# A change to a kernel

A Trainium2 kernel in raw Bass for eight cores. Each change is traced through the code before it is run; then its result is given, and at the end why.

## The inputs

From the reference program:

~~~python
D_MODEL = 1024
BATCH = 1
SEQ = 1024
DEPTH = 1
N_POOL_GROUPS = 4
POOL_WINDOWS = (2, 4, 8, 16)
D_POOL = D_MODEL // 2
POOL_GROUP_DIM = D_POOL // N_POOL_GROUPS
HEAD_DIM = 64
D_ATTN = D_MODEL - D_POOL
N_HEADS = D_ATTN // HEAD_DIM
D_MIX = D_POOL + D_ATTN
D_IN = D_POOL + 3 * D_ATTN
D_FF = ((8 * D_MODEL // 3 + 255) // 256) * 256
CONV_WIDTH = 3
Q_BLOCK = 128
N_MOD = 6
EPS = 1e-6
kernel_name = "hybrid_pool_stickbreaking_convffn_adaln"
_drawn_inputs = setup_inputs
def setup_inputs(seed: int = 0) -> dict:
    key = jax.random.key(seed)
    ks = jax.random.split(key, 20)
    f32 = jnp.float32
    n = lambda k, shape, s: jax.random.normal(k, shape, f32) * s
    return {
        "x": n(ks[0], (BATCH, SEQ, D_MODEL), 1.0),
        "c": n(ks[1], (BATCH, D_MODEL), 1.0),
        "ada_w": n(ks[2], (DEPTH, D_MODEL, N_MOD * D_MODEL), 0.5 * D_MODEL ** -0.5),
        "ada_b": n(ks[3], (DEPTH, N_MOD * D_MODEL), 0.02),
        "norm1_g": 1.0 + n(ks[4], (DEPTH, D_MODEL), 0.05),
        "w_in": n(ks[5], (DEPTH, D_MODEL, D_IN), D_MODEL ** -0.5),
        "pool_w": n(ks[6], (DEPTH, N_POOL_GROUPS, POOL_GROUP_DIM, POOL_GROUP_DIM), POOL_GROUP_DIM ** -0.5),
        "pool_b": n(ks[7], (DEPTH, N_POOL_GROUPS, POOL_GROUP_DIM), 0.02),
        "pool_scale": 1.0 + n(ks[8], (DEPTH, D_POOL), 0.1),
        "q_norm_g": 1.0 + n(ks[9], (DEPTH, HEAD_DIM), 0.05),
        "k_norm_g": 1.0 + n(ks[10], (DEPTH, HEAD_DIM), 0.05),
        "attn_out_g": 1.0 + n(ks[11], (DEPTH, N_HEADS, HEAD_DIM), 0.05),
        "w_out": n(ks[12], (DEPTH, D_MIX, D_MODEL), D_MIX ** -0.5),
        "norm2_g": 1.0 + n(ks[13], (DEPTH, D_MODEL), 0.05),
        "w_up": n(ks[14], (DEPTH, D_MODEL, 2 * D_FF), D_MODEL ** -0.5),
        "conv_w": n(ks[15], (DEPTH, CONV_WIDTH, 2 * D_FF), CONV_WIDTH ** -0.5),
        "conv_b": n(ks[16], (DEPTH, 2 * D_FF), 0.02),
        "w_down": n(ks[17], (DEPTH, D_FF, D_MODEL), D_FF ** -0.5),
    }
def setup_inputs(seed=0):
    import zlib
    import numpy as np
    out = dict(_drawn_inputs(seed))
    spreads = {}
    factors = {'norm1_g': 3.821,
     'pool_b': 8.0,
     'pool_scale': 3.098,
     'q_norm_g': 8.0,
     'k_norm_g': 8.0,
     'attn_out_g': 5.294,
     'norm2_g': 3.852,
     'conv_b': 8.0}
    for name, (base, spread) in spreads.items():
        noise = np.random.default_rng([zlib.crc32(name.encode()), seed]).standard_normal(out[name].shape)
        drawn = base * np.exp(spread * noise) if base else spread * noise
        out[name] = __import__('jax').numpy.asarray(drawn.astype(out[name].dtype))
    for name, factor in factors.items():
        out[name] = (out[name] * factor).astype(out[name].dtype)
    return out
~~~

## The kernel

This version passes the check below. Parts that the changes do not touch are left out, as marked.

~~~python
from contextlib import ExitStack
import numpy as np
import concourse.bass as bass
from concourse import mybir
F32 = mybir.dt.float32
F32R = mybir.dt.float32r
BF16 = mybir.dt.bfloat16
ALU = mybir.AluOpType
ACT = mybir.ActivationFunctionType
AXIS = mybir.AxisListType
P = 128
CORES = 8
S = 1024
D = 1024
KT = D // P
DP = 512
GROUPS = 4
POOL_WINDOWS = (2, 4, 8, 16)
HEADS, HD = 8, 64
PAIRS = HEADS * HD // P
DFF = 2816
FT = DFF // P
NB = S // P
CONV_HALO = 2
HALO = 18
Q = P + CONV_HALO
OWN = P + HALO
QOFF = HALO - CONV_HALO
EPS = 1e-6
MASKED = -1e30
CH = 1024
HALF = 512
UNIT_HEADS = ((0, 3), (3, 6), (6, 8))
UNIT_COLS = tuple((a * Q, b * Q) for a, b in UNIT_HEADS)
NU = len(UNIT_HEADS)
# ... lines 36 to 43 left out
KBUFS = 5
# ... lines 45 to 49 left out
POOL_IN = 1
DOWN_LAG = 2
SUMS_IN = ((16, 17, 18, 19), (20, 21, 22, 23), (24, 25, 26, 27), (28, 29, 30, 31), (32, 33, 34, 35), (36, 37, 38, 39), (), ())
# ... lines 53 to 61 stand in the diff
    for name, n in fields:
        cols[name] = slice(end, end + n)
        end += n
    return cols, end
FIRST_COL, FIRST_END = columns_of(FIRST)
PAR_COL, PAR_END = columns_of(PAR)
TAB_COL, TAB_END = columns_of(TAB)
# ... lines 69 to 87 left out
def hybrid_layer(nc, w, cb, xb, xr, xo, first, par, tab, tab2, g2b, pw, out):
    with ExitStack() as ctx:
# ... lines 90 to 98 left out
        def new(name, shape, dt=F32):
            n = 4 if dt != BF16 else 2
            for d in shape[1:]:
                n *= d
# ... lines 103 to 109 stand in the diff
        mod_sum = new("mod_sum", [P, 5 * KT])
        modc = new("modc", [P, 5 * KT])
        gain = new("gain", [P, 2 * KT])
        qk_gain = new("qk_gain", [P, 1])
        x_own = new("x_own", [P, KT, OWN])
        ring = [new(f"ring{j}", [P, CH]) for j in range(RING0)]
# ... lines 116 to 118 left out
        ring += [at(f"ring{RING0 + j}", [P, CH], F32, kv_at + 4 * CH * j) for j in range(RING1)]
        x_at = take(2 * XBUFS * KT * P * 4)
        x_buf = lambda name, j, shape, dt, off=0: at(name, shape, dt, x_at + 4 * KT * P * j + off)
        x_hi = [x_buf(f"x_hi{b}", X_HOME[b][0], [P, KT, P], F32R) for b in range(NB)]
# ... lines 123 to 130 left out
        shift_b = new("shift_b", [P, 2 * HALF])
        q_pad = new("q_pad", [P, HEADS, Q])
# ... lines 133 to 139 left out
        ksum, krstd = new("ksum", [P, HEADS]), new("krstd", [P, HEADS])
        shift_sum = [at("shift_sum_k", [P, HALF], F32, k_at), at("shift_sum_v", [P, HALF], F32, kT_at + HALF * 4)]
        rstd_own = at("rstd_own", [P, OWN], F32, kT_at + HALF * 4)
        tab2_sb = at("tables2", [P, TAB2_END], F32, kn_at + HALF * 4)
# ... lines 144 to 151 stand in the diff
        qsq = at("qsq", [P, PAIRS * Q], F32, z_at)
        wpool, gate2_b = x_buf("wpool", 0, [P, GROUPS, P], F32), x_buf("gate2_b", 2, [P, D], F32)
        acc = [x_buf(f"gate2_acc{j}", 3, [P, 2, 256], F32, 2048 * j) for j in range(2)]
        osq = x_buf("osq", XBUFS + 4, [P, PAIRS * Q], F32)
        x2T, h2 = zbuf("x2T", 0), zbuf("h2", 1)
        sq2 = zbuf("sq2", 2)
# ... lines 158 to 166 left out
        ps = ctx.enter_context(nc.psum_tensor("ps", [P, 8, 512], F32))
        KP, VP, KTB, Z0, O0 = 0, 1, 2, 3, 6
        def c_(name, a=0, b=None):
            t, sl = ((par_sb, PAR_COL[name]) if name in PAR_COL else (tab_sb, TAB_COL[name]) if name in TAB_COL else
                     (first_sb, FIRST_COL[name]))
# ... lines 172 to 178 stand in the diff
        s_par, s_avg, s_tab, s_tab2 = sem("params_in"), sem("head_average_in"), sem("tables_in"), sem("copied_tables_in")
        s_xo, s_g2b, s_pw, s_out = (sem("x_own_in"), sem("gate2_bias_in"), sem("pool_weights_in"), sem("rows_stored"))
        s_ring = [sem(f"ring_in{j}") for j in range(len(ring))]
        s_fill, s_setup = sem("fills_done"), sem("constants_ready")
# ... lines 183 to 197 left out
        s_k, s_v, s_kev, s_vev = sem("k_in_psum"), sem("v_in_psum"), sem("k_rows_ready"), sem("v_rows_ready")
        s_kraw, s_vraw = sem("k_raw_out_of_psum"), sem("v_raw_out_of_psum")
        s_ksq, s_ksum, s_krstd, s_kn = sem("k_squared"), sem("k_square_sums"), sem("k_rstd"), sem("k_normed")
# ... lines 201 to 208 stand in the diff
        s_proj, s_x2, s_sq2, s_ms2, s_rstd2, s_h2a, s_h2 = (
            sem("out_proj_in_psum"), sem("x2_ready"), sem("x2_squared"), sem("x2_mean_squares"), sem("x2_rstd"),
# ... lines 211 to 241 left out
        def released(chunk):
# ... lines 243 to 249 left out
            return (({"xr": s_xsq, "ada": s_adasum, "down": s_wdlo, "out": s_proj, "gate": s_gate,
# ... lines 251 to 258 left out
        def uc(g):
            return slice(*UNIT_COLS[g])
# ... lines 261 to 266 stand in the diff
            return ps[:, (Z0 + 2, VP, O0, O0 + 1, KP)[b], :] if b < EARLY else unit_ps("k", b)
        def v_ps(b):
# ... lines 269 to 273 left out
        def quarter(j):
            return slice(256 * j, 256 * j + 256)
        def residual(engine, j):
            cols = quarter(j)
            return engine.tensor_tensor(out_rows[:, cols], out_rows[:, cols], x2_rows[:, cols], ALU.add)
# ... lines 279 to 289 left out
        def _(sp):
            sp.dma_start(c_row[:, :], cb).then_inc(s_cb, 16)
            n_w = 0
            for chunk in STREAM:
                j = slot_of[chunk]
                if chunk == ("out", OUT_FIRST):
                    sp.wait_ge(s_k, NB)
                    sp.wait_ge(s_v, NB)
                if prev_in[chunk] is not None:
                    for done in released(prev_in[chunk]):
                        sp.wait_ge(*done)
                if chunk[0] == "u":
                    sp.wait_ge(s_v, chunk[1] + 1)
                if chunk[0] in ROWS_IN:
                    src = xb[chunk[1] - 1] if chunk[0] == "x" else xr[chunk[1]]
# ... lines 305 to 307 left out
                sp.dma_start(ring[j][:, :], src).then_inc(s_ring[j], 16)
                if chunk == ("ada", 0):
                    sp.dma_start(par_sb[:, :], par).then_inc(s_par, 16)
                if chunk == ("wk", 0):
                    sp.dma_start(first_sb[:, :], first).then_inc(s_first, 16)
                if chunk == ("x", 2):
                    sp.dma_start(x_own[:, :, :], xo).then_inc(s_xo, 16)
# ... lines 315 to 323 stand in the diff
                    sp.dma_start(gate2_b[:, :], g2b).then_inc(s_g2b, 16)
            for j in range(QUARTERS):
                cols = quarter(j)
                sp.wait_ge(s_rows[j], 1)
                sp.dma_start(out[:, cols], out_rows[:, cols]).then_inc(s_out, 16)
            sp.wait_ge(s_out, 16 * QUARTERS)
        @block.gpsimd
        def _(pool):
            g_ = nc.gpsimd
            g_.memset(zeros_b[:, :], 0.0).then_inc(s_fill, 1)
            g_.memset(ones[:, :], 1.0).then_inc(s_fill, 1)
            g_.memset(q_pad[:, :, :], 0.0).then_inc(s_fill, 1)
# ... lines 336 to 340 left out
            def pooling():
                u, a, b = u_cols, win_a, win_b
                pool.wait_ge(s_ucols, 2)
                pool.wait_ge(s_tab, 16)
# ... lines 345 to 352 left out
                for win, g0 in ((a, 0), (b, 1)):
                    chained(g_.tensor_tensor(win[:, g0::2, QOFF:], win[:, g0::2, QOFF:], inv[:, g0::2, :], ALU.mult))
                    g_.tensor_tensor(u[:, g0::2, QOFF:], win[:, g0::2, QOFF:], u[:, g0::2, QOFF:],
                                     ALU.subtract).then_inc(s_pooled, 1)
            def gate2_sums(j):
                a, summed = acc[j % 2], GATE2_STEPS * j
                both = flat(a[:, :, :])
                for half in range(2):
                    chunk = ("gate2", 2 * j + half)
                    pool.wait_ge(*arrived(chunk))
                    blocks = raw(chunk).rearrange("p (k n) -> p k n", k=4)
# ... lines 364 to 386 left out
        def _(act):
            a_ = nc.scalar
# ... lines 389 to 410 left out
            def own_rstd():
                act.wait_ge(s_ms, 1)
                a_.activation(rstd_own[:, :], ps[:, KTB, 0:OWN], ACT.Ln, bias=EPS, scale=1.0 / D).then_inc(s_msread, 1)
                act.wait_ge(s_msread, 1)
                a_.activation(rstd_own[:, :], rstd_own[:, :], ACT.Exp, scale=-0.5).then_inc(s_rstd, 1)
# ... lines 416 to 421 left out
            def row_rstd(b):
                act.wait_ge(*arrived(("xr", b)))
                a_.activation(raw(("xr", b)), raw(("xr", b)), ACT.Square, accum_out=xss[:, b:b + 1]).then_inc(s_xsq, 1)
                act.wait_ge(s_xsq, b + 1)
                a_.activation(rstd_x[:, b:b + 1], xss[:, b:b + 1], ACT.Ln, bias=EPS, scale=1.0 / D).then_inc(s_rstdln, 1)
                act.wait_ge(s_rstdln, b + 1)
                a_.activation(rstd_x[:, b:b + 1], rstd_x[:, b:b + 1], ACT.Exp, scale=-0.5).then_inc(s_rstdx, 1)
            def shift_row(half):
                act.wait_ge(s_shps, half + 1)
                a_.activation(shift_b[:, HALF * half:HALF * half + HALF], ps[:, KTB, :], ACT.Identity).then_inc(s_shb, 1)
            def query_squares():
                act.wait_ge(s_qk, KT)
                for bank, n, lo in ((Z0, 3 * Q, 0), (Z0 + 1, Q, 3 * Q)):
                    a_.activation(qsq[:, lo:lo + n], ps[:, bank, 0:n], ACT.Square).then_inc(s_qsq, 1)
            def query_rstd():
                for j, (bank, n, lo) in enumerate(((Z0 + 2, 3 * Q, 0), (KTB, Q, 3 * Q))):
                    act.wait_ge(s_qms, j + 1)
                    a_.activation(qsq[:, lo:lo + n], ps[:, bank, 0:n], ACT.Ln, bias=EPS).then_inc(s_qrstd, 1)
                act.wait_ge(s_qrstd, 2)
                a_.activation(qsq[:, :], qsq[:, :], ACT.Exp, scale=-0.5).then_inc(s_qrstd, 1)
            def pooled_input(j, bank, a, b):
                act.wait_ge(s_used, (3, 4)[j])
                a_.activation(u_cols[:, a:b, :], ps[:, bank, 0:(b - a) * OWN].rearrange("p (g t) -> p g t", t=OWN),
                              ACT.Identity).then_inc(s_ucols, 1)
            def key_raw(b):
                act.wait_ge(s_k, K_NTH[b])
                a_.activation(k_rows[b][:, :], k_ps(b), ACT.Identity).then_inc(s_kraw, 1)
            def value_raw(b):
                act.wait_ge(s_v, b + 1)
                a_.activation(v_rows[b][:, :], v_ps(b), ACT.Identity).then_inc(s_vraw, 1)
# ... lines 452 to 458 stand in the diff
            def key_rstd(b):
                act.wait_ge(s_ksum, b + 1)
                if b:
                    act.wait_ge(s_kn, b)
                a_.activation(krstd[:, :], ksum[:, :], ACT.Ln, bias=EPS, scale=1.0 / HD).then_inc(s_krstd, 1)
                act.wait_ge(s_krstd, 2 * b + 1)
                a_.activation(krstd[:, :], krstd[:, :], ACT.Exp, scale=-0.5).then_inc(s_krstd, 1)
            def key_cols(b):
                act.wait_ge(s_kturn, b + 1)
                if b >= 2:
                    act.wait_ge(s_z, NU * (b - 1))
                a_.activation(kT[b % 2][:, :], ps[:, KTB, :], ACT.Identity).then_inc(s_kT, 1)
            def softlog(b):
                for g in range(NU):
                    act.wait_ge(s_z, NU * b + g + 1)
# ... lines 474 to 479 stand in the diff
                        a_.activation(soft[:, uc(g)], soft[:, uc(g)], ACT.Exp, scale=-1.0).then_inc(s_exp, 1)
                    if g:
                        act.wait_ge(s_exp, NU * b + g)
                        a_.activation(soft[:, uc(g - 1)], soft[:, uc(g - 1)], ACT.Ln, bias=1.0).then_inc(s_ln, 1)
            def weights(b):
                for g in range(NU):
                    act.wait_ge(s_e, NU * b + g + 1)
# ... lines 487 to 497 stand in the diff
            x_high(0)
            wk_high(1)
# ... lines 500 to 533 left out
            for b in range(NB):
# ... lines 535 to 538 left out
                if b + 1 < NB:
                    key_cols(b + 1)
                if 0 < b < 6:
                    key_squares(b + 2)
                    key_rstd(b + 2)
# ... lines 544 to 551 stand in the diff
                    key_rstd(2)
                    row_rstd(3)
                    row_rstd(4)
# ... lines 555 to 562 left out
            act.wait_ge(s_av, NB)
            for j in range(2):
                a_.activation(osq[:, 2 * Q * j:2 * Q * j + 2 * Q], ps[:, O0 + j, 0:2 * Q], ACT.Square).then_inc(s_osq, 1)
            for j in range(2):
                act.wait_ge(s_oms, j + 1)
                sl = osq[:, 2 * Q * j:2 * Q * j + 2 * Q]
                a_.activation(sl, ps[:, Z0 + j, 0:2 * Q], ACT.Ln, bias=EPS).then_inc(s_orstd, 1)
                act.wait_ge(s_orstd, 2 * j + 1)
                a_.activation(sl, sl, ACT.Exp, scale=-0.5).then_inc(s_orstd, 1)
            for m in range(KT):
                act.wait_ge(s_x2, m + 1)
                a_.activation(sq2[:, Q * m:Q * m + Q], x2T[:, Q * m:Q * m + Q], ACT.Square).then_inc(s_sq2, 1)
            act.wait_ge(s_ms2, 1)
            a_.activation(rstd2[:, :], ps[:, Z0 + 2, 0:Q], ACT.Ln, bias=EPS, scale=1.0 / D).then_inc(s_rstd2, 1)
            act.wait_ge(s_rstd2, 1)
            a_.activation(rstd2[:, :], rstd2[:, :], ACT.Exp, scale=-0.5).then_inc(s_rstd2, 1)
            act.preload_act_table_set("silu_and_others")
            act.wait_ge(s_first, 16)
            a_.activation(c_act[:, :], c_("c"), ACT.Silu).then_inc(s_cact, 1)
            for j in range(2):
                act.wait_ge(s_xturn, j + 1)
                a_.activation(x2_rows[:, 512 * j:512 * j + 512], ps[:, O0 + j, :], ACT.Identity).then_inc(s_xrows, 1)
            def conv_base(f, half, src, dst, ready):
# ... lines 586 to 589 left out
                a_.activation(dst[f % 2][:, :], src[:, CONV_HALO:], ACT.Identity,
                              scale=c_("conv_w", 2 * 2 * FT + j, 2 * 2 * FT + j + 1),
# ... lines 592 to 610 left out
        def _(dve):
            v_ = nc.vector
# ... lines 613 to 619 left out
                return v_.tensor_tensor(modc[:, a:a + KT], mod_sum[:, a:a + KT], c_("ada_b", a, a + KT), ALU.add)
# ... lines 621 to 627 left out
                v_.tensor_scalar(gain[:, k:k + 1], mod_sum[:, k:k + 1], modc[:, k:k + 1], c_("n1", k, k + 1), ALU.add,
                                 ALU.mult).then_inc(s_gain, 1)
# ... lines 630 to 632 left out
                v_.tensor_scalar(modc[:, n:n + 1], mod_sum[:, n:n + 1], c_("ada_b", n, n + 1), None,
                                 ALU.add).then_inc(s_shift, 1)
# ... lines 635 to 644 left out
            def x_low(b):
                dve.wait_ge(s_xhi, X_NTH[b])
                src, hi, lo = x_cols(b)
                v_.tensor_tensor(lo, src, hi.bitcast(F32), ALU.subtract).then_inc(s_xlo, 1)
# ... lines 649 to 662 left out
            def key_rows(b):
                rows = k_rows[b % KBUFS][:, :]
# ... lines 665 to 674 left out
                normed_rows(rows, src, b, slice(0, HALF)).then_inc(s_kev, 1)
            def value_rows(b):
# ... lines 677 to 684 left out
                normed_rows(v_rows[b][:, :], src, b, slice(HALF, 2 * HALF)).then_inc(s_vev, 1)
            def key_sums(b):
# ... lines 687 to 689 left out
                v_.tensor_reduce(ksum[:, :], ksq[b % 2][:, :].rearrange("p (h d) -> p h d", d=HD), AXIS.X,
                                 ALU.add).then_inc(s_ksum, 1)
            def key_norm(b):
                dve.wait_ge(s_krstd, 2 * b + 2)
# ... lines 694 to 720 stand in the diff
                    v_.tensor_scalar(mix[:, g, :], y_ps(g), c_("pool_b", g, g + 1), c_("pool_s", g, g + 1), ALU.add,
                                     ALU.mult).then_inc(s_mixp, 1)
            def gate2_quarter(j, f):
# ... lines 724 to 726 left out
                v_.tensor_tensor(gate2_b[:, cols], gate2_ps(f), gate2_b[:, cols], ALU.add).then_inc(s_g2, 1)
            def padded_queries():
                dve.wait_ge(s_qrstd, 3)
                dve.wait_ge(s_setup, 1)
                dve.wait_ge(s_fill, 3)
                for bank, n, m in ((Z0, 3, 0), (Z0 + 1, 1, 3)):
                    for par in range(2):
                        rows = slice(HD * par, HD * par + HD)
                        v_.scalar_tensor_tensor(out=q_pad[rows, 2 * m + par:2 * (m + n):2, :],
# ... lines 736 to 738 left out
                                                op0=ALU.mult, op1=ALU.mult).then_inc(s_qpad, 1)
# ... lines 740 to 744 left out
            chained(v_.tensor_scalar(modc[:, 0:KT], c_("ada_b", 0, KT), 1.0, None, ALU.add))
            v_.scalar_tensor_tensor(out=qk_gain[:, :], in0=c_("q_g"), scalar=HD ** -0.5, in1=c_("k_g"),
                                    op0=ALU.mult, op1=ALU.mult).then_inc(s_setup, 1)
# ... lines 748 to 769 left out
            v_.tensor_tensor(h_own[:, :, :], x_own[:, :, :], bc(rstd_own[:, :], [P, KT, OWN], 1),
                             ALU.mult).then_inc(s_ownnorm, 1)
            wv_low(3)
            shift_product("wk", 0)
            for k in range(1, KT):
                ada_sum(KT + k)
                shift_of(k)
                if k < 5:
                    wv_low(3 + k)
# ... lines 779 to 786 stand in the diff
                    dve.wait_ge(s_tab2, 16)
                    for b in range(2):
                        v_.tensor_copy(mask_b[b][:, :], tab2_sb[:, TAB2_COL[f"mask{b}"]]).then_inc(s_setup, 1)
# ... lines 790 to 794 left out
            padded_queries()
            key_sums(1)
# ... lines 797 to 804 stand in the diff
                    value_rows(7)
                elif b:
# ... lines 807 to 821 stand in the diff
                    value_rows(1)
                    for n in sums[1:3]:
# ... lines 824 to 826 left out
                    x_low(5)
                elif b == 1:
# ... lines 829 to 852 stand in the diff
            dve.wait_ge(s_osq, 1)
            for which in (GATE1, SHIFT2):
                add_bias(which).then_inc(s_mod, 1)
            chained(add_bias(SCALE2))
            v_.scalar_tensor_tensor(out=gain[:, KT:2 * KT], in0=modc[:, KT * SCALE2:KT * SCALE2 + KT], scalar=1.0,
                                    in1=c_("n2"), op0=ALU.add, op1=ALU.mult).then_inc(s_mod, 1)
            for p in range(PAIRS):
                dve.wait_ge(s_orstd, 2 * (p // 2) + 2)
                v_.scalar_tensor_tensor(out=mix[:, GROUPS + p, :], in0=ps[:, O0 + p // 2, Q * (p % 2):Q * (p % 2) + Q],
                                        scalar=c_("out_g", p, p + 1), in1=osq[:, Q * p:Q * p + Q], op0=ALU.mult,
                                        op1=ALU.mult).then_inc(s_mixo, 1)
            dve.wait_ge(s_mod, 3)
            for m in range(KT):
                dve.wait_ge(s_proj, min(3 * (m // 3) + 3, KT))
                v_.scalar_tensor_tensor(out=x2T[:, Q * m:Q * m + Q], in0=proj_ps(m),
                                        scalar=modc[:, KT * GATE1 + m:KT * GATE1 + m + 1], in1=x_own[:, m, QOFF:],
                                        op0=ALU.mult, op1=ALU.add).then_inc(s_x2, 1)
            def shifted(k):
# ... lines 871 to 873 left out
                v_.scalar_tensor_tensor(out=h2[:, sl], in0=h2[:, sl], scalar=modc[:, col:col + 1], in1=c_("keep"),
                                        op0=ALU.add, op1=ALU.mult).then_inc(s_h2, 1)
            dve.wait_ge(s_rstd2, 2)
            for k in range(KT):
                sl = slice(Q * k, Q * k + Q)
                v_.scalar_tensor_tensor(out=h2[:, sl], in0=x2T[:, sl], scalar=gain[:, KT + k:KT + k + 1], in1=rstd2[:, :],
                                        op0=ALU.mult, op1=ALU.mult).then_inc(s_h2a, 1)
# ... lines 881 to 935 left out
        def _(pe):
# ... lines 937 to 939 left out
            def add(dst, lhsT, rhs):
                return t_.matmul(dst, lhsT, rhs, start=False, stop=True, skip_group_check=True)
            def own_mean_squares():
                pe.wait_ge(s_fill, 2)
                pe.wait_ge(s_sq, 1)
                for k in range(KT):
                    mm = t_.matmul(ps[:, KTB, 0:OWN], ones[:, :], sq[:, k, :], start=(k == 0), stop=(k == KT - 1))
# ... lines 947 to 950 left out
            def column_tile(dst, chunk, moving):
                pe.wait_ge(*arrived(chunk))
                for k in range(KT):
                    mm = t_.matmul(dst, raw(chunk, k), moving(k), start=(k == 0), stop=(k == KT - 1))
# ... lines 955 to 963 left out
            def keys(b, k):
# ... lines 965 to 969 left out
                mm = products(b, k, k_ps(b), wk_hi, wk_lo)
                if k == KT - 1:
                    mm.then_inc(s_k, 1)
            def values(b, k):
# ... lines 974 to 977 left out
                mm = products(b, k, v_ps(b), wv_hi, wv_lo)
                if k == KT - 1:
                    mm.then_inc(s_v, 1)
# ... lines 981 to 983 left out
            def queries(k):
                pe.wait_ge(s_hown, k + 1)
                pe.wait_ge(*arrived(("q", k // 2)))
                for m in range(PAIRS):
                    mm = add(ps[:, Z0 + m // 3, Q * (m % 3):Q * (m % 3) + Q], half_of("q", k)[:, P * m:P * m + P],
                             h_own[:, k, QOFF:])
                mm.then_inc(s_qk, 1)
            def shift_row(half):
                pe.wait_ge(*((s_shk, s_shv)[half], KT))
                pe.wait_ge(*((s_msread, s_kT)[half], 1))
                t_.matmul(ps[:, KTB, :], ones[:, :], shift_sum[half][:, :], start=True, stop=True).then_inc(s_shps, 1)
            def query_means():
                pe.wait_ge(s_avg, 16)
                for j, (dst, n, lo) in enumerate(((Z0 + 2, 3 * Q, 0), (KTB, Q, 3 * Q))):
                    pe.wait_ge(s_qsq, j + 1)
                    pe.wait_ge(*((s_kev, 1) if j == 0 else (s_shb, 1)))
                    t_.matmul(ps[:, dst, 0:n], headavg, qsq[:, lo:lo + n], start=True, stop=True).then_inc(s_qms, 1)
            def turn_keys(b):
# ... lines 1002 to 1009 left out
                for p in range(PAIRS):
                    mm = t_.transpose(ps[:, KTB, P * p:P * p + P], kn[b % 2][:, P * p:P * p + P], ident)
                mm.then_inc(s_kturn, 1)
            def scores(b):
                pe.wait_ge(s_kT, b + 1)
# ... lines 1015 to 1020 stand in the diff
                        mm = t_.matmul(z, keys_of, q_pad[:, h, :], start=(h == h0), stop=True, skip_group_check=True)
                        if b < 2:
                            mm = add(z, ident_b[:, :], mask_b[b][:, :])
                    mm.then_inc(s_z, 1)
# ... lines 1025 to 1036 stand in the diff
                for h in range(HEADS):
                    p, rows = h // 2, slice(HD * (h % 2), HD * (h % 2) + HD)
                    mm = add(ps[rows, O0 + p // 2, Q * (p % 2):Q * (p % 2) + Q], v_rows[b][:, HD * h:HD * h + HD],
                             attn[:, Q * h:Q * h + Q])
                mm.then_inc(s_av, 1)
            def project(m, es):
                if 0 in es:
                    pe.wait_ge(*arrived(("out", m)))
                for e in es:
                    mm = add(proj_ps(m), raw(("out", m), e), mix[:, e, :])
                return mm
            pe.wait_ge(s_fill, 1)
# ... lines 1049 to 1073 left out
            query_means()
            for k in range(6, KT):
                values(3, k)
# ... lines 1077 to 1083 stand in the diff
            for k in range(2, KT):
                values(4, k)
            exponents(0)
            turn_keys(1)
            pe.wait_ge(s_vraw, 3)
            for g in range(GROUPS):
                pooled_input(g)
            for b in range(1, NB):
# ... lines 1092 to 1096 left out
                if b == 6:
                    pe.wait_ge(s_pooled, 2)
                    pe.wait_ge(s_pw, 16)
                    pe.wait_ge(s_kev, NB)
                    pe.wait_ge(s_vev, NB)
                    for g in range(GROUPS):
                        mm = t_.matmul(y_ps(g), wpool[:, g, :], u_cols[:, g, QOFF:], start=True, stop=True)
                    mm.then_inc(s_y, 1)
# ... lines 1105 to 1112 left out
                elif b == 6:
                    exponents(b)
                    pe.wait_ge(s_mixp, GROUPS)
# ... lines 1116 to 1119 left out
                else:
                    for m in (4, 5):
                        project(m, range(GROUPS))
                    pe.wait_ge(s_kT, NB)
# ... lines 1124 to 1135 left out
            for m in range(KT):
                pe.wait_ge(s_sq2, m + 1)
                mm = t_.matmul(ps[:, Z0 + 2, 0:Q], ones[:, :], sq2[:, Q * m:Q * m + Q], start=(m == 0), stop=(m == KT - 1))
            mm.then_inc(s_ms2, 1)
            for m in range(KT):
                mm = t_.transpose(ps[:, O0 + m // 4, P * (m % 4):P * (m % 4) + P],
# ... lines 1142 to 1144 left out
            def up(f, half):
# ... lines 1146 to 1151 left out
                mm = column_tile(dst, chunk, lambda k: h2[:, Q * k:Q * k + Q])
                if half and f in GATE2_IN:
                    mm = gate2_rows(GATE2_IN[f], f)
                mm.then_inc(s_gate if half == 0 else s_val, 1)
            def down(f):
# ... lines 1157 to 1159 left out
                for h in range(2):
                    for j, (a, b) in enumerate(parts):
# ... lines 1162 to 1164 left out
                        mm = t_.matmul(ps[:, KP + h, :], a[n][:, :], b[n][:, 512 * h:512 * h + 512],
                                       start=(f == 0 and j == 0), stop=(f == FT - 1 and j == 2))
                    if h or f == FT - 1:
                        mm.then_inc(s_down, 1)
            for kind in ("gate", "val"):
                pe.wait_ge(*arrived((kind, 0)))
            for k in range(KT):
                pe.wait_ge(s_h2, k + 1)
                for half, (kind, ready) in enumerate((("gate", s_gate), ("val", s_val))):
                    mm = t_.matmul(up_ps(0, half), raw((kind, 0), k), h2[:, Q * k:Q * k + Q], start=(k == 0),
                                   stop=(k == KT - 1))
                    if k == KT - 1:
                        mm.then_inc(ready, 1)
# ... lines 1178 to 1184 left out
def tiles(a, k):
    return np.ascontiguousarray(a.reshape(k, P, -1).transpose(1, 0, 2))
def lay_out(i):
    ada, w_in, w_out, w_up, w_dn = (np.asarray(i[n])[0] for n in ("ada_w", "w_in", "w_out", "w_up", "w_down"))
    def chunk(kind, n):
# ... lines 1190 to 1193 left out
        if kind == "gate2":
            j, half = divmod(n, 2)
            lo = D * ADA_ORDER[GATE2] + 256 * j
            return tiles(ada[512 * half:512 * half + 512, lo:lo + 256], 4)
        if kind in ("q", "wk", "wv"):
            lo = DP + HALF * ("q", "wk", "wv").index(kind)
            return tiles(w_in[2 * P * n:2 * P * n + 2 * P, lo:lo + HALF], 2)
# ... lines 1201 to 1203 left out
        return tiles(src[:, lo:lo + P], KT)
    w = np.stack([chunk(*c).reshape(P, CH) for c in STREAM if c[0] not in ROWS_IN])
    col = lambda a: np.asarray(a).reshape(-1, P).T
    ada_b = np.asarray(i["ada_b"])[0].reshape(6, D)
# ... lines 1208 to 1215 stand in the diff
        "k_g": np.tile(np.asarray(i["k_norm_g"])[0], 2)[:, None], "conv_w": col(i["conv_w"]), "conv_b": col(i["conv_b"]),
    }
    for name, a in fill.items():
        dst, cols = (par, PAR_COL) if name in PAR_COL else (tab, TAB_COL) if name in TAB_COL else (tab2, TAB2_COL)
        dst[:, cols[name]] = a
    g2b = np.ascontiguousarray(np.broadcast_to(ada_b[ADA_ORDER[GATE2]], (P, D)))
    cb = np.ascontiguousarray(np.broadcast_to(np.asarray(i["c"]).reshape(D), (P, D)))
    pw = np.ascontiguousarray(np.asarray(i["pool_w"])[0].transpose(1, 0, 2))
    first = np.concatenate([col(i["c"]), np.eye(P, dtype=np.float32)], 1)
    return w, cb, first, par, tab, tab2, g2b, pw
# ... lines 1226 to 1233 stand in the diff
    inv = [1.0 / np.where(pos >= 0, np.minimum(pos + 1, win), win) for win in POOL_WINDOWS]
    tab[:, TAB_COL["invcnt"]] = np.concatenate(inv).astype(np.float32)
    par[:, PAR_COL["expmask"]] = np.where(np.arange(NB) <= n, 0.0, MASKED)
    par[:, PAR_COL["valid"]] = 1.0 if n else 0.0
    tab[:, TAB_COL["keep"]] = np.where(pos >= 0, 1.0, 0.0)
    return xb, xr, xo, par, tab
def build_program(nc):
    n_w = sum(c[0] not in ROWS_IN for c in STREAM)
    shapes = {"w": (n_w, P, CH), "cb": (P, D), "xb": (NB - 1, P, CH), "xr": (NB, P, D), "xo": (P, KT, OWN),
              "first": (P, FIRST_END), "par": (P, PAR_END), "tab": (P, TAB_END), "tab2": (P, TAB2_END), "g2b": (P, D), "pw": (P, GROUPS, P)}
    aps = [nc.dram_tensor(name, shape, F32, kind="ExternalInput").ap() for name, shape in shapes.items()]
    out = nc.dram_tensor("rows", (P, D), F32, kind="ExternalOutput").ap()
    hybrid_layer(nc, *aps, out)
def kernel(**inputs):
    import concourse.bacc as bacc
    from concourse.bass_utils import run_bass_kernel_spmd
    w, cb, first, par, tab, tab2, g2b, pw = lay_out(inputs)
    xT = np.ascontiguousarray(np.asarray(inputs["x"])[0].T)
    maps = []
    for n in range(CORES):
        xb, xr, xo, par_n, tab_n = core_arrays(n, xT, par, tab)
# ... lines 1255 to 1260 left out
~~~

## The check

Each version is built for the chip and then run in the instruction-level simulator with its race detector on. The run must end, and the outputs must be finite and agree with the reference within bounds. A version can fail by a data race, a semaphore race, a deadlock, NaN or inf, wrong values, a read of memory that it has not written, or a refusal by the build. The simulator fills memory that was never written with NaN and refuses most reads of bytes that still belong to an earlier tile.

## Change 1, to the kernel above

~~~diff
--- before.py
+++ after.py
@@ -53,9 +53,9 @@
 OUT_FIRST = 5
 GATE2_IN = {6: 0, 9: 1, 12: 2, 15: 3}
 FIRST = (("c", KT), ("ident", P))
-PAR = (("expmask", NB), ("valid", 1), ("ada_b", 5 * KT), ("n1", KT), ("n2", KT), ("pool_b", GROUPS), ("pool_s", GROUPS),
+PAR = (("expmask", NB), ("edge", 2), ("valid", 1), ("ada_b", 5 * KT), ("n1", KT), ("n2", KT), ("pool_b", GROUPS), ("pool_s", GROUPS),
        ("out_g", PAIRS), ("q_g", 1), ("k_g", 1), ("conv_w", 3 * 2 * FT), ("conv_b", 2 * FT))
-TAB = (("headavg", P), ("tri", P), ("keep", Q), ("invcnt", GROUPS * Q))
+TAB = (("headavg", P), ("tri0", P), ("tri1", P), ("keep", Q), ("invcnt", GROUPS * Q))
 TAB2 = (("mask0", Q), ("mask1", Q))
 def columns_of(fields):
     cols, end = {}, 0
@@ -103,7 +103,6 @@
             return at(name, shape, dt, take(n))
         first_sb, par_sb, tab_sb = new("first", [P, FIRST_END]), new("params", [P, PAR_END]), new("tables", [P, TAB_END])
         ones = new("ones", [P, P])
-        negones = new("negones", [P, P], F32R)
         zeros_b, ident_b = new("zeros_b", [P, 512], BF16), new("ident_b", [P, P], BF16)
         mask_b = [new(f"mask_b{b}", [P, Q], BF16) for b in range(2)]
         c_act, c_row = new("c_act", [P, KT]), new("c_row", [P, D])
@@ -144,8 +143,8 @@
         u_cols = new("u_cols", [P, GROUPS, OWN])
         z_at = take(8 * HEADS * Q * 4)
         zbuf = lambda name, j, dt=F32: at(name, [P, HEADS * Q], dt, z_at + HEADS * Q * 4 * j)
-        soft, loss, later, attn = zbuf("soft", 0), zbuf("loss", 1), zbuf("later", 2), zbuf("attn", 3)
-        later_hi, later_lo = zbuf("later_hi", 6, F32R), zbuf("later_lo", 7, F32R)
+        soft, loss, carry, attn = zbuf("soft", 0), zbuf("loss", 1), zbuf("carry", 2), zbuf("attn", 3)
+        z_edge = zbuf("z_edge", 6)
         ring += [at(f"w_key{j}", [P, CH], F32, z_at + 4 * CH * j) for j in range(KT // 2)]
         ring += [at(f"w_value{j}", [P, CH], F32, z_at + 4 * CH * (KT // 2 + j)) for j in range(KT // 2)]
         ring += [x_buf(f"w_u{g}", g, [P, CH], F32) for g in range(GROUPS)]
@@ -172,7 +171,7 @@
             return t[:, sl.start + a:(sl.stop if b is None else sl.start + b)]
         def bc(ap, shape, axis):
             return ap.unsqueeze(axis).broadcast_to(shape)
-        ident, headavg, tri = c_("ident"), c_("headavg"), c_("tri")
+        ident, headavg, tris = c_("ident"), c_("headavg"), (c_("tri0"), c_("tri1"))
         def sem(name):
             return ctx.enter_context(nc.semaphore(name))
         s_cb, s_first = sem("c_rows_in"), sem("first_in")
@@ -201,8 +200,8 @@
         s_kturn, s_kT = sem("k_turned"), sem("kT_ready")
         s_z, s_abs, s_exp, s_ln, s_loss = (sem("scores_ready"), sem("abs_ready"), sem("exp_ready"), sem("softlog_ready"),
                                            sem("loss_ready"))
-        s_laterhi, s_laterlo = sem("later_hi_ready"), sem("later_lo_ready")
-        s_later, s_e, s_attn, s_av = sem("later_ready"), sem("exponent_ready"), sem("attn_ready"), sem("attn_used")
+        s_zedge, s_lossown = sem("edge_scores_ready"), sem("own_loss_ready")
+        s_carry, s_e, s_attn, s_av = sem("carry_ready"), sem("exponent_ready"), sem("attn_ready"), sem("attn_used")
         s_pool, s_pooled, s_y, s_mixp = (sem("pool_step"), sem("pooled_ready"), sem("pool_map_in_psum"),
                                          sem("pool_mix_ready"))
         s_osq, s_oms, s_orstd, s_mixo = sem("o_squared"), sem("o_mean_squares"), sem("o_rstd"), sem("o_mix_ready")
@@ -261,6 +260,8 @@
         def zps(g):
             a, b = UNIT_COLS[g]
             return ps[:, Z0 + g, 0:b - a]
+        def edge(b):
+            return slice(P - 32, P) if b % 2 else slice(0, 32)
         def unit_ps(kind, b):
             return ps[:, (KP, VP)[UNITS.index((kind, b)) % 2], :]
         def k_ps(b):
@@ -315,9 +316,9 @@
                 if chunk == ("ada", 12):
                     sp.dma_start(tab2_sb[:, :], tab2).then_inc(s_tab2, 16)
                 if chunk == ("ada", 14):
-                    sp.dma_start(tab_sb[:, 0:2 * P], tab[:, 0:2 * P]).then_inc(s_avg, 16)
+                    sp.dma_start(tab_sb[:, 0:3 * P], tab[:, 0:3 * P]).then_inc(s_avg, 16)
                 if chunk == ("xr", 4):
-                    sp.dma_start(tab_sb[:, 2 * P:], tab[:, 2 * P:]).then_inc(s_tab, 16)
+                    sp.dma_start(tab_sb[:, 3 * P:], tab[:, 3 * P:]).then_inc(s_tab, 16)
                 if chunk == ("out", 0):
                     sp.wait_ge(s_v, 7)
                     sp.dma_start(wpool[:, :, :], pw).then_inc(s_pw, 16)
@@ -452,7 +453,7 @@
             def key_squares(b):
                 act.wait_ge(s_kev, b + 1)
                 if b == 1:
-                    act.wait_ge(s_setup, 5)
+                    act.wait_ge(s_setup, 4)
                 if b >= 2:
                     act.wait_ge(s_kturn, b - 1)
                 a_.activation(ksq[b % 2][:, :], k_rows[b % KBUFS][:, :], ACT.Square).then_inc(s_ksq, 1)
@@ -474,6 +475,8 @@
                     if b:
                         act.wait_ge(s_loss, NU * (b - 1) + g + 1)
                     a_.activation(soft[:, uc(g)], zps(g), ACT.Abs).then_inc(s_abs, 1)
+                if b + 1 < NB:
+                    edge_scores(b)
                 for g in range(NU + 1):
                     if g < NU:
                         act.wait_ge(s_abs, NU * b + g + 1)
@@ -487,11 +490,12 @@
                     if b:
                         act.wait_ge(s_av, b)
                     a_.activation(attn[:, uc(g)], zps(g), ACT.Exp, bias=c_("expmask", b, b + 1)).then_inc(s_attn, 1)
-            def later_high(b):
+            def edge_scores(b):
                 for g in range(NU):
-                    act.wait_ge(s_later, NU * b + g + 1)
-                    act.wait_ge(s_e, NU * b + g + 1)
-                    a_.activation(later_hi[:, uc(g)], later[:, uc(g)], ACT.Identity).then_inc(s_laterhi, 1)
+                    if b:
+                        act.wait_ge(s_carry, NU * (b - 1) + g + 1)
+                    a_.activation(z_edge[edge(b), uc(g)], zps(g)[edge(b), :], ACT.Identity,
+                                  scale=c_("edge", b % 2, b % 2 + 1)[edge(b), :]).then_inc(s_zedge, 1)
             x_high(1)
             wk_high(0)
             x_high(2)
@@ -544,8 +548,6 @@
                 if b in (1, 2):
                     x_high(b + 5)
                 weights(b)
-                if b + 1 < NB:
-                    later_high(b)
                 if b == 0:
                     value_raw(4)
                     key_squares(2)
@@ -694,27 +696,38 @@
                 v_.tensor_tensor(kn[b % 2][:, :].rearrange("p (h d) -> p h d", d=HD),
                                  k_rows[b % KBUFS][:, :].rearrange("p (h d) -> p h d", d=HD),
                                  bc(krstd[:, :], [P, HEADS, HD], 2), ALU.mult).then_inc(s_kn, 1)
+            def own_loss(b, g):
+                dve.wait_ge(s_ln, NU * b + g + 1)
+                if b + 1 < NB:
+                    dve.wait_ge(s_zedge, NU * b + g + 1)
+                if b:
+                    dve.wait_ge(s_e, NU * (b - 1) + g + 1)
+                v_.scalar_tensor_tensor(out=loss[:, uc(g)], in0=zps(g), scalar=0.0, in1=soft[:, uc(g)], op0=ALU.max,
+                                        op1=ALU.add).then_inc(s_lossown if b else s_loss, 1)
+            def add_carry(b, g):
+                rows = edge(b - 1)
+                dve.wait_ge(s_lossown, NU * (b - 1) + g + 1)
+                v_.tensor_tensor(loss[rows, uc(g)], loss[rows, uc(g)], carry[rows, uc(g)],
+                                 ALU.subtract).then_inc(s_loss, 1)
             def losses(b):
+                if b == 0:
+                    for g in range(NU):
+                        own_loss(b, g)
+                else:
+                    own_loss(b, 0)
+                    own_loss(b, 1)
+                    add_carry(b, 0)
+                    own_loss(b, 2)
+                    add_carry(b, 1)
+                    add_carry(b, 2)
+            def carries(b):
+                rows = edge(b)
                 for g in range(NU):
-                    dve.wait_ge(s_ln, NU * b + g + 1)
-                    if b:
-                        dve.wait_ge(s_e, NU * (b - 1) + g + 1)
-                    v_.scalar_tensor_tensor(out=loss[:, uc(g)], in0=zps(g), scalar=0.0, in1=soft[:, uc(g)],
-                                            op0=ALU.max, op1=ALU.add).then_inc(s_loss, 1)
-            def later_sums(b):
-                for g in range(NU):
-                    if b:
-                        dve.wait_ge(s_loss, NU * b + g + 1)
-                        dve.wait_ge(s_laterlo, NU * (b - 1) + g + 1)
-                        v_.tensor_tensor(later[:, uc(g)], later[:, uc(g)], loss[:, uc(g)], ALU.add).then_inc(s_later, 1)
-                    else:
-                        dve.wait_ge(s_loss, g + 1)
-                        v_.tensor_copy(later[:, uc(g)], loss[:, uc(g)]).then_inc(s_later, 1)
-            def later_low(b):
-                for g in range(NU):
-                    dve.wait_ge(s_laterhi, NU * b + g + 1)
-                    v_.tensor_tensor(later_lo[:, uc(g)], later[:, uc(g)], later_hi[:, uc(g)].bitcast(F32),
-                                     ALU.subtract).then_inc(s_laterlo, 1)
+                    dve.wait_ge(s_e, NU * b + g + 1)
+                    dve.wait_ge(s_attn, NU * b + g + 1)
+                    v_.scalar_tensor_tensor(out=carry[rows, uc(g)], in0=zps(g)[rows, :],
+                                            scalar=c_("edge", b % 2, b % 2 + 1)[rows, :], in1=z_edge[rows, uc(g)],
+                                            op0=ALU.mult, op1=ALU.subtract).then_inc(s_carry, 1)
             def pool_maps():
                 dve.wait_ge(s_y, 1)
                 for g in range(GROUPS):
@@ -779,8 +792,6 @@
                 shift_product("wk", k)
                 shift_product("wv", k - 1)
                 if k == 4:
-                    dve.wait_ge(s_fill, 2)
-                    v_.tensor_scalar(negones[:, :], ones[:, :], -1.0, None, ALU.mult).then_inc(s_setup, 1)
                     dve.wait_ge(s_first, 16)
                     v_.tensor_copy(ident_b[:, :], ident).then_inc(s_setup, 1)
                 if k == 5:
@@ -797,8 +808,6 @@
             key_norm(1)
             for b in range(NB):
                 sums = SUMS_IN[b]
-                if b:
-                    later_low(b - 1)
                 if b in (2, 3):
                     key_rows(b + 3)
                 elif b == 6:
@@ -807,15 +816,15 @@
                     for n in sums[:1]:
                         ada_sum(n)
                 losses(b)
-                if b + 1 < NB:
-                    later_sums(b)
                 if b == 6:
+                    carries(6)
                     pool_maps()
                 if 0 < b < 6:
                     key_sums(b + 2)
                 if b == 0:
                     key_rows(2)
                     value_rows(0)
+                    carries(0)
                     key_sums(2)
                     ada_sum(sums[0])
                     key_norm(2)
@@ -829,24 +838,28 @@
                     value_rows(2)
                     key_rows(4)
                     key_norm(3)
+                    carries(1)
                     x_low(6)
                     for n in sums[1:]:
                         ada_sum(n)
                     value_rows(3)
                 elif b == 2:
-                    x_low(7)
                     key_norm(4)
                     value_rows(4)
+                    carries(2)
+                    x_low(7)
                     for n in sums:
                         ada_sum(n)
                 elif b == 3:
                     key_rows(7)
                     key_norm(5)
+                    carries(3)
                     for n in sums:
                         ada_sum(n)
                 elif b < 6:
                     value_rows(b + 1)
                     key_norm(b + 2)
+                    carries(b)
                     for n in sums[1:]:
                         ada_sum(n)
             dve.wait_ge(s_adasum, 5 * KT)
@@ -1015,6 +1028,7 @@
                 for g, (h0, h1) in enumerate(UNIT_HEADS):
                     if b:
                         pe.wait_ge(s_attn, NU * (b - 1) + g + 1)
+                        pe.wait_ge(s_carry, NU * (b - 1) + g + 1)
                     for h in range(h0, h1):
                         z = ps[:, Z0 + g, Q * (h - h0):Q * (h - h0) + Q]
                         keys_of = kT[b % 2][:, P * (h // 2):P * (h // 2) + P]
@@ -1025,12 +1039,7 @@
             def exponents(b):
                 for g in range(NU):
                     pe.wait_ge(s_loss, NU * b + g + 1)
-                    mm = add(zps(g), tri, loss[:, uc(g)])
-                    if b:
-                        pe.wait_ge(s_laterlo, NU * (b - 1) + g + 1)
-                        add(zps(g), negones[:, :], later_hi[:, uc(g)])
-                        mm = add(zps(g), negones[:, :], later_lo[:, uc(g)])
-                    mm.then_inc(s_e, 1)
+                    add(zps(g), tris[b % 2], loss[:, uc(g)]).then_inc(s_e, 1)
             def outputs(b):
                 pe.wait_ge(s_vev, b + 1)
                 pe.wait_ge(s_attn, NU * b + NU)
@@ -1077,7 +1086,7 @@
             turn_keys(0)
             for k in range(2):
                 values(4, k)
-            pe.wait_ge(s_setup, 5)
+            pe.wait_ge(s_setup, 4)
             pe.wait_ge(s_qpad, 4)
             scores(0)
             shift_row(1)
@@ -1208,8 +1217,9 @@
     r, t = np.arange(P)[:, None], np.arange(Q)[None, :]
     par, tab, tab2 = (np.zeros((P, end), np.float32) for end in (PAR_END, TAB_END, TAB2_END))
     fill = {
-        "tri": np.where(r >= r.T, -1.0, 0.0), "headavg": (r // HD == r.T // HD) / float(HD),
-        "mask0": np.where(r + CONV_HALO >= t, MASKED, 0.0), "mask1": np.where(r >= P - CONV_HALO + t, MASKED, 0.0),
+        "tri0": np.where(r >= r.T, -1.0, 0.0), "tri1": np.where(r <= r.T, -1.0, 0.0), "headavg": (r // HD == r.T // HD) / float(HD),
+        "mask0": np.where(r + CONV_HALO >= t, MASKED, 0.0), "mask1": np.where(P - 1 - r >= P - CONV_HALO + t, MASKED, 0.0),
+        "edge": np.concatenate([r == 0, r == P - 1], 1),
         "ada_b": np.concatenate([col(ada_b[v]) for v in ADA_ORDER[:5]], 1),
         "n1": col(i["norm1_g"]), "n2": col(i["norm2_g"]), "pool_b": col(i["pool_b"]), "pool_s": col(i["pool_scale"]),
         "out_g": col(i["attn_out_g"]), "q_g": np.tile(np.asarray(i["q_norm_g"])[0], 2)[:, None],
@@ -1226,8 +1236,9 @@
 def core_arrays(n, xT, par, tab):
     shifted = np.zeros((D, S), np.float32)
     shifted[:, S - P * (n + 1):] = xT[:, :P * (n + 1)]
-    xb = np.stack([tiles(shifted[:, S - P * (b + 1):S - P * b], KT).reshape(P, CH) for b in range(1, NB)])
-    xr = np.stack([np.ascontiguousarray(shifted[:, S - P * (b + 1):S - P * b].T) for b in range(NB)])
+    blocks = [shifted[:, S - P * (b + 1):S - P * b][:, ::-1 if b % 2 else 1] for b in range(NB)]
+    xb = np.stack([tiles(np.ascontiguousarray(a), KT).reshape(P, CH) for a in blocks[1:]])
+    xr = np.stack([np.ascontiguousarray(a.T) for a in blocks])
     xo = tiles(shifted[:, S - OWN:], KT)
     par, tab = par.copy(), tab.copy()
     pos = P * n - CONV_HALO + np.arange(Q)
~~~

### Trace

1. Hunks in order.
- `PAR` gains `edge` (2 columns). `TAB` replaces `tri` by `tri0`, `tri1`.
- `negones` goes.
- `later`, `later_hi`, `later_lo` become `carry` (z slot 2) and `z_edge` (slot 6).
- `tris`; three semaphores out, three in.
- `edge(b)` gives rows 0:32 or 96:128.
- The `s_avg` DMA carries 3P columns, `s_tab` the rest.
- `s_setup` thresholds go 5 to 4.
- ACT: `edge_scores(b)` inside `softlog`; `later_high` gone.
- DVE: `own_loss`, `add_carry`, `carries`; `negones` write gone; `x_low(7)` moved.
- PE: `scores` waits `s_carry`; `exponents` is one matmul.
- Host: odd blocks reversed, masks and triangles to match.

2. Layout. `TAB` starts headavg 0:128, tri0 128:256, tri1 256:384, keep from 384. The DMA split at `3 * P` = 384 matches. PE waits `s_avg` 16 in `query_means`, before `exponents(0)`, so both triangles have landed. `edge` is filled by `np.concatenate([r == 0, r == P - 1], 1)`, shape (128, 2). Before each tensor is rounded up to 32 bytes, the added bytes are 8 for par and 512 for tab, against 512 freed by `negones`: 8 more net.

3. Arithmetic. For b=0, out[c] = -sum of loss[r] over r >= c, so row 0 holds z minus the whole block's loss. `carries(0)` computes 1*exponent - z_edge at row 0, i.e. minus the total, and 0*x - 0 in rows 1..31. For b=1 the tokens are reversed, `tri1` sums r <= c, and `loss[rows] - carry[rows]` with rows = `edge(0)` adds the total to row 0, which every c includes. Row 127 then holds both totals, `edge(1)` = 96:128 takes it, and at b=2 `tri0` sums r >= c, which includes row 127. The middle trips alternate in the same way, and b=7 reads carry from b=6 at rows 0:32.

4. Does the mask of -1e30 swallow a carry? In block 0, row 0 is masked where 2 >= t, and then every row of that column is masked, so the loss is max(z,0)+ln(1+0)=0 and the carry must be 0. Exponent and z are the same -1e30 value, so the difference is 0. In block 1 the carrying row 127 satisfies 0 >= 126+t for no t. Unmasked scores are finite, and the subtraction costs fp32 rounding only.

5. Host reversal. `blocks` feeds both `xb` and `xr`, so keys, values and `rstd_x` share one order. Block 0 and `xo` stay natural. `mask1` uses P-1-r for the reversed row. Attention sums over rows, so order within a block is free.

6. Who owns z slot 6 before its first write? HEADS*Q*4 = 4160, so `z_edge` covers 24960..29120, over w_value2 (24576..28672) and w_value3. The write now follows only `s_z` of block 0, earlier than `later_hi` did. `scores(0)` waits `s_qpad` 4, and the printed raw-weight splits and shift products stand on DVE ahead of `padded_queries`. The `wv` splits that `values(5..7)` read cannot be here, since `later_hi` overwrote these bytes at block 0. The last shift product falls in an omitted line; `soft` relies on the same edge.

7. Counts. `s_setup` gets qk_gain 1, ident_b 1, masks 2: 4. `s_loss` gets 3 at b=0 from `own_loss`, then 3 per block from `add_carry`. `s_lossown` starts at b=1, and its waits are NU*(b-1)+g+1: 1,2,3 at b=1 and 19,20,21 at b=7. `s_zedge` and `s_carry` get 3 per block for 0..6. `carries` is called for 0, 1, 2, 3, 4, 5 and 6.

8. Could PE add the triangle while ACT still reads z? `own_loss` waits `s_zedge` NU*b+g+1 before its increment, and `exponents` waits `s_loss`. `carries` waits `s_e` and `s_attn`, and `scores(b+1)` waits `s_carry`. So each Z bank passes ACT, DVE, PE, ACT, DVE, PE without overlap.

9. `add_carry` reads `carry`, which DVE itself wrote, and the Trainium skill says the DRAIN does not make that safe. The path is `s_carry` -> `scores(b)` -> `s_z` -> `softlog` -> `s_ln` -> `own_loss(b, g)`, whose wait stands ahead of `add_carry(b, g)`. The loss bytes are covered by `s_lossown`. The `z_edge` rewrite waits `s_carry`. `par` reaches ACT through `s_setup`/`s_qpad`, whose DVE producer uses `q_g`.

10. Operands. Rows start at 0 or 96 in every input, pointer scalar and output, so no pair differs in quadrant. `carries` has one PSUM tensor input. ACT and DVE may read PSUM.

11. Deadlock: `scores(b+1)` now needs DVE to reach `carries(b)`. At b=0, after `losses(0)`, only `key_rows(2)` and `value_rows(0)` stand ahead, the latter fed by `shift_row(1)`, issued before `exponents(0)`. At b=1 `key_norm(3)` needs ACT `key_rstd(3)`, placed before `weights(1)`. At b=2 `x_low(7)` follows `carries(2)`, so key block 7 must not be demanded by PE before `exponents(2)`. `key_rows(5)` and `key_rows(6)` open b=2 and b=3 and `key_rows(7)` comes later in b=3, which agrees with key block 7 being finished in trip 3; the PE lines are omitted.

12. At b=6, `carries(6)` precedes `pool_maps`. PE issues `exponents(b)` before `pe.wait_ge(s_mixp, GROUPS)`, so `s_e` comes. `s_attn` needs `weights(6)`, behind `key_cols(7)`, hence `turn_keys(7)` on PE. If that stood after the `s_mixp` wait, a cycle would close; its line is omitted and no printed line puts it there.

13. Weighing. Values, banks and counts close. The riskiest access is the `carry` read in `add_carry`, closed by the `s_ln` wait in `own_loss` through `scores`' `s_carry` wait. What remains is a possible wait cycle at b=2 or b=6 in omitted PE lines. The forecast is a pass.

Verdict before the run: it passes the check (chance of passing: 77 in 100).

### Result

The version passed the check. It also gave the right result on a Trainium2 chip.

## Why change 1 passed

A near version failed with a data race:

~~~text
PsumBankConflict: PSUM bank conflict (core 0): Activation READ(ps) and the earlier DVE READ(ps) both use PSUM bank 3, partitions 0-31, and nothing orders them: the earlier instruction is DVE instruction #91 and engine Activation is only synchronized with DVE instructions through #88.
[cut]
~~~

From that version to this one:

~~~diff
--- before.py
+++ after.py
@@ -725,5 +725,5 @@
                 for g in range(NU):
                     dve.wait_ge(s_e, NU * b + g + 1)
-                    dve.wait_ge(s_zedge, NU * b + g + 1)
+                    dve.wait_ge(s_attn, NU * b + g + 1)
                     v_.scalar_tensor_tensor(out=carry[rows, uc(g)], in0=zps(g)[rows, :],
                                             scalar=c_("edge", b % 2, b % 2 + 1)[rows, :], in1=z_edge[rows, uc(g)],
~~~

The score banks could most easily have broken. After `exponents(b)` adds into `zps(g)`, two engines read that bank: ACT in `weights(b)`, with `Exp` into `attn`, and DVE in `carries(b)`, which forms `carry` from `zps(g)[rows, :]`. The PSUM skill page makes ACT and DVE reads of one bank and quadrant at the same time a collision, so two reads need an order.

Here `carries` holds `dve.wait_ge(s_attn, NU * b + g + 1)` beside its `s_e` wait. `s_attn` is raised by the `Exp` itself, so DVE reads after ACT has finished. The next ACT read of the bank, `Abs` of block b+1, needs `s_z`, and `scores(b+1)` waits for both `s_attn` and `s_carry`.

The near version waited for `s_zedge` in that place. That orders only the `z_edge` copy, which `own_loss` already waits for. `Exp` and the carry read were then both released by `s_e`, and no wait ordered one after the other. The message names an Activation read and an earlier DVE read of bank 3, partitions 0-31. Bank 3 is `Z0`, unit 0, and rows 0:32 are `edge(b)` for even b, and the one wait that differs orders `carries` after the `Exp`, so the pair is `weights` against `carries`. The rule is on the skill page; the message shows that the checker enforces it.

The trace in hindsight. The forecast was right. Step 8 decided it: the chain "ACT, DVE, PE, ACT, DVE, PE" includes the `s_attn` wait in `carries`, though the step asked about PE against ACT and never tested `Exp` against the carry read as two readers. Step 13 ranked the `carry` read in `add_carry` as the riskiest access; that edge does hold. Steps 6, 11 and 12 rested partly on left-out lines: the last shift product before `z_edge` is written, the place of key block 7's products relative to `exponents(2)`, and the place of its turning at b=6. The simulator pass settles those doubts for the checker, and the correct chip result agrees with it.

To carry over. When a change adds a second engine's read of a PSUM bank, check that a semaphore raised by the first reader orders the two; a wait on the producer that both readers share leaves them free to collide.
